# A change to a kernel

A Trainium2 kernel in raw Bass. Each change is traced through the code before it is run; then its result is given, and at the end why.

## The inputs

From the reference program:

~~~python
D_MODEL = 1024
BATCH = 1
SEQ = 256
DEPTH = 2
F32 = jnp.float32
EPS = 1e-6
MEM_LEN = 256
MAX_POS_OFFSET = 1024
SSM_WIDTH = 512
SSM_GROUP = 16
SSM_GROUPS = SSM_WIDTH // SSM_GROUP
SSM_STATE = 64
DT_MIN = 1e-3
DT_MAX = 1e-1
ATT_HEAD_DIM = 64
ATT_SLOTS = 4
DIL_PAIRS = ((128, 1), (512, 4), (2048, 16))
N_DIL = len(DIL_PAIRS)
ATT_HEADS = ATT_SLOTS * N_DIL
ATT_WIDTH = ATT_HEADS * ATT_HEAD_DIM
ATT_OUT = ATT_SLOTS * ATT_HEAD_DIM
BLOCK = 128
ROPE_THETA = 10000.0
X_HEADS = 4
X_HEAD_DIM = 128
X_WIDTH = X_HEADS * X_HEAD_DIM
N_BRANCH = 3
IN_COLS = SSM_WIDTH + 3 * ATT_WIDTH + X_WIDTH + N_BRANCH * D_MODEL
D_FF = 2816
N_EXPERTS = 8
TOP_K = 2
D_FF_EXPERT = 3584
N_DENSE = (DEPTH + 1) // 2
N_MOE = DEPTH // 2
kernel_name = 'hybrid_s5_dilated_memory_moe_block'
~~~

The reference program's inputs, by name, type and shape:

~~~text
x: float32 [1, 256, 1024]
mem: float32 [1, 256, 1024]
positions: int32 [1, 256]
norm_mix: float32 [2, 1024]
w_in: float32 [2, 1024, 6400]
ssm_a_re: float32 [2, 32, 64]
ssm_a_im: float32 [2, 32, 64]
ssm_log_dt: float32 [2, 32]
ssm_b_re: float32 [2, 32, 64, 16]
ssm_b_im: float32 [2, 32, 64, 16]
ssm_c_re: float32 [2, 32, 16, 64]
ssm_c_im: float32 [2, 32, 16, 64]
ssm_d: float32 [2, 512]
ssm_w_glu: float32 [2, 512, 1024]
w_ssm_out: float32 [2, 512, 1024]
att_q_norm: float32 [2, 64]
att_k_norm: float32 [2, 64]
w_att_out: float32 [2, 256, 1024]
norm_mem: float32 [2, 1024]
w_mem_kv: float32 [2, 1024, 1024]
mem_q_norm: float32 [2, 128]
mem_k_norm: float32 [2, 128]
w_mem_out: float32 [2, 512, 1024]
w_o: float32 [2, 1024, 1024]
norm_ffn: float32 [2, 1024]
ffn_w_gate: float32 [1, 1024, 2816]
ffn_w_up: float32 [1, 1024, 2816]
ffn_w_down: float32 [1, 2816, 1024]
moe_w_router: float32 [1, 1024, 8]
moe_w_gate: float32 [1, 8, 1024, 3584]
moe_w_up: float32 [1, 8, 1024, 3584]
moe_w_down: float32 [1, 8, 3584, 1024]
~~~

## The kernel

This version passes the check below. Parts that the changes do not touch are left out, as marked.

~~~python
import math
from contextlib import ExitStack
import numpy as np
import concourse.bass as bass
from concourse import mybir
F32 = mybir.dt.float32
F32R = mybir.dt.float32r
I32 = mybir.dt.int32
ALU = mybir.AluOpType
ACT = mybir.ActivationFunctionType
AX = mybir.AxisListType
P = 128
BANK = 512
NEG = -1e30
EPS = 1e-6
TWO_PI = 2 * math.pi
# ... lines 17 to 21 left out
def decoder_trunk(nc, x_in, mem_in, positions, norm_mix, w_in, a_re, a_im, log_dt, b_re, b_im,
# ... lines 23 to 25 left out
    _, SEQ, D = x_in.shape
    MEM = mem_in.shape[1]
    L = norm_mix.shape[0]
    C = SEQ // P
    KD = D // P
    COLS = w_in.shape[2]
    GROUPS, STATE = a_re.shape[1:]
    GCH = b_re.shape[3]
    SSM = GROUPS * GCH
    KS = SSM // P
    NJ = GROUPS * STATE // P
# ... lines 37 to 42 left out
    AW = HEADS * HD
    XD = g_mq.shape[1]
    XW = w_mem_kv.shape[2] // 2
    XH = XW // XD
    Q0, K0, V0, MQ0, GATE0 = SSM, SSM + AW, SSM + 2 * AW, SSM + 3 * AW, SSM + 3 * AW + XW
    FF = ffn_gate.shape[2]
# ... lines 49 to 52 left out
    KT = TILE // BANK
# ... lines 54 to 58 left out
    NF = FF // 256
# ... lines 60 to 66 left out
    def sem(name):
        if name not in sems:
            sems[name] = ctx.enter_context(nc.semaphore(name))
        return sems[name]
    def buffers(stack):
        return lambda name, shape, dt=F32: stack.enter_context(nc.sbuf_tensor(name, shape, dt))
    with ctx:
        sb = buffers(ctx)
        ps = ctx.enter_context(nc.psum_tensor("ps", [P, 8, BANK], F32))
        def renamed(name, shape, dt):
            with ExitStack() as place:
                return place.enter_context(nc.sbuf_tensor(name, shape, dt))
# ... lines 79 to 83 left out
        hT = sb("hT", [P, KD, SEQ])
# ... lines 85 to 89 left out
        ident = sb("ident", [P, P])
        ones = sb("ones", [P, P])
        before = sb("before", [P, P])
# ... lines 93 to 103 left out
        half_pi = sb("half_pi", [P, 1])
# ... lines 105 to 124 left out
        bT = mb("bT", [P, NJ // 4, 2, P])
        gT_lo = renamed("gT_lo", [P, KS, SEQ], F32R)
        cT = mb("cT", [P, NJ, 2, 2 * GCH])
# ... lines 128 to 130 left out
        spT = mb("spT", [P, 8, NJ])
        dt16 = mb("dt16", [NJ, 2])
# ... lines 133 to 136 left out
        scale_mq = mb("scale_mq", [P, C, XH])
        stat = mb("stat", [P, 8, 4])
# ... lines 139 to 144 stand in the diff
        sb1 = buffers(first)
        invf = sb1("invf", [P, HD // 2])
# ... lines 147 to 150 left out
        first.close()
        late = ExitStack()
        lb = buffers(late)
        squares = ExitStack()
        t1 = buffers(squares)("t1", [P, 2, C, AW])
        t2 = buffers(squares)("t2", [P, 2, C, AW])
# ... lines 157 to 196 left out
        def spread(a, axis, n):
            a = a.unsqueeze(axis)
            shape = list(a.shape)
# ... lines 200 to 206 left out
        TABLE_PIECES = ((0, 2), (2, NJ))
        def table(t, j0, j1):
            return t[:, j0:j1, :].rearrange("p j t -> p (j t)")
# ... lines 210 to 215 left out
        oT = (xT_hi[:, 0:2], xT_lo[:, 0:2])
        omem = z[:, :, MQ0:MQ0 + XW]
# ... lines 218 to 230 stand in the diff
            t = [blocks(w_mem_kv[l], KT * i, KT * i + KT, BANK * n, BANK * n + BANK)
                 for n in range(2) for i in range(2)]
# ... lines 233 to 248 left out
        def tile_uses():
            uses, col, mid = [], 0, 0
# ... lines 251 to 285 left out
        assert (SSM_COLS + 1) * BANK >= GATE0 and len(FILL) == UNITS + 2
        BATCHES = (("h", KD // 2), ("ssm", 1), ("b", 2), ("c", 2), ("u", KS // 2), ("qk", HEADS // 2), ("mem_qk", XH),
                   ("att_out", 1), ("mem_out", XH // 2), ("merged", KD // 2), ("ffn", KD // 2))
# ... lines 289 to 295 stand in the diff
        params = sem("params_loaded")
        lrates = [sem(f"layer_rates_loaded{l}") for l in range(L)]
        lparams = [sem(f"layer_params_loaded{l}") for l in range(L)]
        N_SMALL = 7
        BASE = [0, MIX_TILES + FFN_TILES]
        ctx.enter_context(nc.allow_non_contiguous_dma(reason="gains and skips by channel: small"))
# ... lines 302 to 317 stand in the diff
            def load(n, src, shift=0, blocks_=None, cols_=slice(None)):
                if n >= R:
# ... lines 320 to 325 left out
                v = ring[:, n % R, :].rearrange("p (k n) -> p k n", k=blocks_ or src.shape[1])
                sp.dma_start(v[:, :, cols_], src).then_inc(full[n % R], 16)
# ... lines 328 to 378 left out
            def moe_src(e, f, i):
                w = (moe_gate, moe_gate, moe_up, moe_up)[i]
                src = w[0].rearrange("e k n -> (e k) n")[
                    bass.ds(e * D + (i % 2) * KT * P, KT * P), bass.ds(f * BANK, BANK)]
                return src.rearrange("(k p) n -> p k n", p=P)
            def moe_down_src(e, f, i):
                src = moe_down[0].rearrange("e k n -> (e k) n")[
# ... lines 386 to 417 left out
        def _(pool):
            built = sem("pool_chain")
            n = [0]
            def chain(ins):
                n[0] += 1
                ins.then_inc(built, 1)
# ... lines 424 to 442 left out
            def rsqrt_mean(dst, src, count, of, done, eps=EPS):
                pool.wait_ge(*of)
                chain(nc.gpsimd.tensor_scalar(src, src, 1.0 / count, eps, ALU.mult, ALU.add))
                nc.gpsimd.tensor_tensor(dst, src, half_neg[:, 0:src.shape[1]], ALU.pow).then_inc(done, 1)
# ... lines 447 to 454 stand in the diff
                        for g in range(NG):
# ... lines 456 to 458 left out
                for v in range(NJ // 2):
                    w = wv[v % 2]
                    pool.wait_ge(sem("states_turned"), NJ // 2 * l + v + 1)
# ... lines 462 to 466 left out
                           (sem("mk_squared"), l + 1), sem("mk_rs"))
# ... lines 468 to 473 stand in the diff
            used = [0]
            def batch(ins, wait=None):
                if wait:
                    pe.wait_ge(*wait)
                if tr[0] >= 4:
                    pe.wait_ge(sem("transposed_used"), tr[0] - 3)
                col = 0
                for a in ins:
                    o = ps[0:a.shape[1], 4 + tr[0] % 4, col:col + a.shape[0]]
                    last = nc.tensor.transpose(o, a, ident[0:a.shape[0], 0:a.shape[0]])
                    col += a.shape[0]
                tr[0] += 1
                last.then_inc(sem("transposed"), 1)
# ... lines 487 to 501 left out
            def part(n, i, tiles, lhs, k_tile, width=BANK, between=None):
                pair = 2 * (acc[0] % 2)
                if acc[0] >= 2 and i == 0:
                    pe.wait_ge(sem("columns_used"), acc[0] - 1)
                split = len(lhs) == 2
                if split:
                    w_hi, w_lo = split_weights(n + i, width)
                else:
                    w = tile(n + i, width)
                for c in range(C):
                    for k in range(k_tile):
                        kk = i * k_tile + k
                        o, t = ps[:, pair + c, 0:width], slice(c * P, (c + 1) * P)
                        first, end = kk == 0, kk == tiles * k_tile - 1
                        if split:
                            last = split_product(o, lhs[0][:, kk, t], lhs[1][:, kk, t], w_hi[:, k, :], w_lo[:, k, :],
                                                 first, end)
                        else:
                            last = nc.tensor.matmul(o, lhs[0][:, kk, t], w[:, k, :], start=first, stop=end,
                                                    skip_group_check=True)
                    if c == 0 and between is not None:
                        between()
                if i < tiles - 1:
                    last.then_inc(sem("middle_tiles_used"), 1)
                else:
                    acc[0] += 1
                    last.then_inc(sem("columns_done"), 1)
            def columns(n, tiles, lhs, k_tile, width=BANK):
                for i in range(tiles):
                    part(n, i, tiles, lhs, k_tile, width)
# ... lines 532 to 544 left out
            def block_pairs(src, k0, k1, wait):
                for k in range(k0, k1, 2):
                    batch([src[:, c, (k + i) * P:(k + i + 1) * P] for i in range(2) for c in range(C)], wait)
            def mixer(l):
                n = BASE[l]
                if l == 0:
                    pe.wait_ge(sem("ident_ready"), 1)
                    pe.wait_ge(sem("mem_loaded"), 16)
                    for k in range(0, KD, 2):
                        batch([h[:, c, (k + i) * P:(k + i + 1) * P] for i in range(2) for c in range(C)])
                        if k == 0:
                            pe.wait_ge(sem("par_loaded"), 16 * 6)
                            nc.tensor.transpose(ps[:, 0, 0:NPAR], par_rows[:], ident[0:NPAR, 0:NPAR]).then_inc(
# ... lines 558 to 564 stand in the diff
                    else:
                        pe.wait_ge(sem("memT_scaled"), 1)
                    part(n, i, 2, memory, KT)
                block_pairs(x, 0, KD, (sem("x_loaded"), 16) if l == 0 else (sem("x_ready"), 1))
                part(n + 2, 0, 2, memory, KT)
                if l == 0:
                    coefficients()
                part(n + 2, 1, 2, memory, KT)
# ... lines 573 to 585 stand in the diff
                part(n + 2, 0, 2, (hT,), KT)
                pe.wait_ge(sem("transposed_used"), tr[0])
                def rotated_input(v):
                    if v > 0:
                        pe.wait_ge(sem("bu_used"), NJ // 2 * l + v)
                    for i in range(2):
                        j = 2 * v + i
                        o = 32 * (j % 4)
                        for r in range(2):
                            last = nc.tensor.matmul(ps[:, 4 + i, r * SEQ:(r + 1) * SEQ], bT[o:o + 32, j // 4, r, :],
                                                    uT[o:o + 32, j // 4, :], start=True, stop=True)
                    last.then_inc(sem("bu_done"), 1)
                def state_output(v):
                    pe.wait_ge(sem("states_ready"), NJ // 2 * l + v + 1)
# ... lines 600 to 617 left out
                def head_blocks(src, o, count, wait):
                    for i in range(0, count, 2):
                        batch([src[:, c, o + (i + d) * P:o + (i + d + 1) * P] for d in range(2) for c in range(C)], wait)
# ... lines 621 to 626 left out
                def scores(u):
# ... lines 628 to 635 left out
                    for g in range(NG):
                        hd = g * SLOTS + s
                        o = HD * (hd % 2)
                        bank, col = 4 + g * nk // BANK, g * nk % BANK
# ... lines 640 to 664 left out
                for s in range(UNITS + 2):
# ... lines 666 to 678 left out
                    if s < len(FILL):
# ... lines 680 to 684 left out
                        elif t == "transposes":
# ... lines 686 to 688 left out
                            for q in range(KS):
                                for c in range(C):
                                    col = (q % 2 * C + c) * P
# ... lines 692 to 724 left out
                part(n + 4, 0, 1, omT, KS, between=lambda: block_pairs(merged, 0, KT, (sem("merged_ready"), 2 * l + 1)))
                n += 5
                pe.wait_ge(sem("transposed_used"), batches_to(l, "mem_out") + 2)
# ... lines 728 to 730 left out
                pe.wait_ge(sem("transposed_used"), batches_to(l, "merged"))
                out_half_part(n, 1, 0)
                out_half_part(n, 1, 1, between=lambda: block_pairs(x, 0, KT, (sem("x_half_ready"), l + 1)))
# ... lines 734 to 738 left out
            def dense():
# ... lines 740 to 770 left out
                def step(f, shift, between=None):
# ... lines 772 to 774 left out
                    down(f, 4, shift, False, False, between)
                pe.wait_ge(sem("transposed_used"), batches_to(0, "ffn") - 2)
                hidden(0, 0, between=lambda: block_pairs(x, KT, KD, (sem("x_mixed"), 1)))
                pe.wait_ge(sem("transposed_used"), batches_to(0, "ffn"))
                hidden(1, 1)
                hidden(2, 0, bank=2)
# ... lines 781 to 787 stand in the diff
            def experts():
                pe.wait_ge(sem("router_loaded"), 16)
                for half in range(2):
                    if half == 1:
                        block_pairs(x, KT, KD, (sem("x_mixed"), 2))
                    pe.wait_ge(sem("transposed_used"), batches_to(1, "ffn") - 2 + 2 * half)
                    if half == 0:
                        pe.wait_ge(sem("columns_used"), COL_TILES * L - 1)
                    for c in range(C):
                        for k in range(half * KT, (half + 1) * KT):
                            last = nc.tensor.matmul(ps[:, LOGIT_BANKS[c], 0:NE], hT[:, k, c * P:(c + 1) * P],
# ... lines 799 to 905 left out
        def _(act):
            emptied = [0]
            cols = [0]
            def from_batch(moves):
                act.wait_ge(sem("transposed"), emptied[0] + 1)
                for dst, src, scale in moves(ps[:, 4 + emptied[0] % 4, :]):
                    last = nc.scalar.activation(dst, src, ACT.Copy, scale=scale)
                emptied[0] += 1
                last.then_inc(sem("transposed_used"), 1)
            def pairs(dst, q, gain=None):
                def moves(b):
                    if gain is None:
                        return [(dst[:, q:q + 2, :], b.rearrange("p (k t) -> p k t", k=2), 1.0)]
                    return [(dst[:, q + i, :], b[:, i * SEQ:(i + 1) * SEQ], gain(q + i)) for i in range(2)]
                return moves
            split_tiles = [0]
            def weights_high(l, count=1):
                for _ in range(count):
# ... lines 924 to 930 left out
                    nc.scalar.activation(hi_m[:, m % 2, :], ring[:, n % R, :], ACT.Copy).then_inc(
                        sem("mixer_hi_ready"), 1)
            def take_columns(dst):
                act.wait_ge(sem("columns_done"), cols[0] + 1)
                pair = 2 * (cols[0] % 2)
                for c in range(C):
                    last = nc.scalar.activation(dst[:, c, :], ps[:, pair + c, 0:dst.shape[2]], ACT.Copy,
                                                scale=rs[:, 2 + c:3 + c])
                cols[0] += 1
                last.then_inc(sem("columns_used"), 1)
            def sum_squares(slot, src, done, junk=h):
                for c in range(C):
# ... lines 943 to 952 stand in the diff
                    act.wait_ge(sem("par_ready"), 1)
                    for q in range(0, KD, 2):
# ... lines 955 to 958 left out
                        for i in range(2):
                            last = nc.scalar.activation(xT_hi[:, q + i, :], b[:, i * SEQ:(i + 1) * SEQ], ACT.Copy,
                                                        scale=gains[:, 1, 0, q + i:q + i + 1])
# ... lines 962 to 964 left out
                    for q in range(0, KD, 2):
                        act.wait_ge(sem("memT_low"), q // 2 + 1)
                        nc.scalar.activation(memT[:, q:q + 2, :], ps[:, 4 + q // 2 % 4, :].rearrange(
                            "p (k t) -> p k t", k=2), ACT.Copy).then_inc(sem("transposed_used"), 1)
                    act.wait_ge(lrates[l], 16 * 3)
                    nc.scalar.activation(dt16[:], dt16[:], ACT.Exp).then_inc(sem("dt_ready"), 1)
# ... lines 971 to 979 left out
                def input_transposed():
# ... lines 981 to 994 stand in the diff
                    nc.scalar.activation(rope[:, 0], turns[:], ACT.Sin, scale=-1.0,
# ... lines 996 to 1003 stand in the diff
                    for c in range(C):
                        last = nc.scalar.activation(kv[:, c, half * BANK:(half + 1) * BANK],
# ... lines 1006 to 1032 stand in the diff
                    for c in range(C):
                        for hd in range(heads):
                            last = nc.scalar.activation(scrap(c, hd), src[:, c, o + hd * dim:o + (hd + 1) * dim],
                                                        ACT.Square, accum_out=sums(c, hd))
                    return last
                for n in range(2, SSM_COLS + 1):
                    if n == SSM_COLS:
# ... lines 1040 to 1042 left out
                        nc.scalar.activation(flat(gT_hi), flat(gT), ACT.Copy).then_inc(sem("gT_hi_ready"), 1)
# ... lines 1044 to 1051 left out
                        nc.scalar.activation(flat(xT_hi), flat(hT), ACT.Copy).then_inc(sem("input_hi_ready"), 1)
# ... lines 1053 to 1076 left out
                for s in range(UNITS + 2):
                    if 1 <= s <= UNITS:
                        w = (4 if s > ATT_UNITS else NG * ((s - 1) // SLOTS + 1)) * P
                        act.wait_ge(sem("slot_done"), (UNITS + 2) * l + s + 1)
                        nc.scalar.activation(pT[:, 0:w], flat_banks(6, 2)[:, 0:w], ACT.Copy).then_inc(
                            sem("probsT_ready"), 1)
                    if s < ATT_UNITS:
                        w = NG * (s // SLOTS + 1) * P
                        act.wait_ge(sem("max_ready"), UNITS * l + s + 1)
                        nc.scalar.activation(pr[:, s % 2, 0:w], sc[:, s % 2, 0:w], ACT.Exp, scale=-1.0,
                                             bias=stat[:, s, 0:1], accum_out=stat[:, s, 1:2]).then_inc(
                                                 sem("probs_ready"), 1)
                    elif s < UNITS:
                        c, hd = (s - ATT_UNITS) // 2, (s - ATT_UNITS) % 2 * 2
                        act.wait_ge(sem("max_ready"), UNITS * l + s + 1)
                        for i in range(2):
                            last = nc.scalar.activation(
                                pr[:, s % 2, i * MEM:(i + 1) * MEM], ps[:, 4, i * MEM:(i + 1) * MEM], ACT.Exp,
                                scale=scale_mq[:, c, hd + i:hd + i + 1], bias=rm[:, 0, c, hd + i:hd + i + 1],
# ... lines 1096 to 1099 left out
                    if s < len(FILL):
# ... lines 1101 to 1113 left out
                        elif t == "transposes":
                            act.wait_ge(sem("columns_done"), cols[0] + 1)
                            pair = 2 * (cols[0] % 2)
                            nc.scalar.activation(flat(soT_hi), flat_banks(pair, 2), ACT.Copy).then_inc(
# ... lines 1118 to 1129 left out
                def operand_high(dst, q):
                    act.wait_ge(sem("transposed"), emptied[0] + 1)
                    b = ps[:, 4 + emptied[0] % 4, :]
                    nc.scalar.activation(dst[:, q:q + 2, :], b.rearrange("p (k t) -> p k t", k=2),
                                         ACT.Copy).then_inc(sem("xT_hi_ready"), 1)
# ... lines 1135 to 1149 left out
            def hi_part(src, src_full, m, shift, after=True, up=None):
# ... lines 1151 to 1155 left out
                nc.scalar.activation(hi[:, m % H, :], src, ACT.Copy).then_inc(sem("hi_ready"), 1)
            def dense():
# ... lines 1158 to 1161 left out
                for half in range(2):
                    act.wait_ge(sem("columns_done"), COL_TILES - 1 + half)
                    split(half, 0, False, 1)
                    for q in range(half * KT, (half + 1) * KT, 2):
                        act.wait_ge(sem("transposed"), emptied[0] + 1)
                        b = ps[:, 4 + emptied[0] % 4, :]
                        for i in range(2):
                            last = nc.scalar.activation(hT_hi[:, q + i, :], b[:, i * SEQ:(i + 1) * SEQ], ACT.Copy,
                                                        scale=gains[:, 2, 0, q + i:q + i + 1])
# ... lines 1171 to 1176 stand in the diff
                    for c in range(C):
                        o = slice(c * 256, (c + 1) * 256)
                        last = nc.scalar.activation(gate_act[:, o], ps[:, bank + c, 0:256], ACT.Silu,
                                                    scale=rs[:, 2 + c:3 + c])
                    last.then_inc(sem("silu_done"), 1)
                def act_hi(f, dst=aT_hi, bank=2):
                    act.wait_ge(sem("actT_done"), f)
                    nc.scalar.activation(dst[:, 0:BANK], ps[:, bank, :], ACT.Copy).then_inc(sem("aT_hi_ready"), 1)
# ... lines 1185 to 1193 left out
                split(2, 0, False, 1)
                act.wait_ge(sem("x_rs"), 2)
# ... lines 1196 to 1205 stand in the diff
                split(FFN_TILES - 2, 0)
                act.wait_ge(sem("act_ready"), NF - 1)
                silu(3 * NF - 2)
                split(FFN_TILES - 1, 0)
                act_hi(NF, end_hi)
# ... lines 1211 to 1213 left out
            def experts():
# ... lines 1215 to 1231 left out
                def gathered_high(count, half):
                    k = slice(half * KT, (half + 1) * KT)
                    act.wait_ge(sem("xe_scaled"), 2 * count - 1 + half)
                    nc.scalar.activation(xe_hi[:, k], xe[:, k], ACT.Copy).then_inc(sem("xe_hi_ready"), 1)
                def expert(e, gathers, last_one):
# ... lines 1237 to 1244 left out
                    def act_hi(a, down_done, dst=aT_hi):
                        act.wait_ge(sem("actT_done"), a)
                        act.wait_ge(sem("split_used"), down_done)
                        nc.scalar.activation(dst[:, 0:BANK], ps[:, 2, :], ACT.Copy).then_inc(sem("aT_hi_ready"), 1)
# ... lines 1249 to 1293 left out
        def _(dve):
# ... lines 1295 to 1310 left out
            def weights_low(l, count=1):
                for _ in range(count):
                    m = split_tiles[0]
                    split_tiles[0] += 1
                    n = BASE[l] + SPLIT[m - l * len(SPLIT)]
                    dve.wait_ge(sem("mixer_hi_ready"), m + 1)
                    V.tensor_tensor(ring_lo[:, n % R, :], ring[:, n % R, :], hi_m[:, m % 2, :].bitcast(F32),
                                    ALU.subtract).then_inc(sem("mixer_lo_ready"), 1)
            operands = [0]
            def operand_low(dst, k0, k1, batch):
                for q in range(k0, k1, 2):
# ... lines 1322 to 1324 left out
                    V.tensor_tensor(dst[1][:, q:q + 2, :], b.rearrange("p (k t) -> p k t", k=2),
                                    dst[0][:, q:q + 2, :].bitcast(F32), ALU.subtract).then_inc(
# ... lines 1327 to 1349 left out
            def constants():
                dve.wait_ge(sem("consts_ready"), 1)
                V.tensor_copy(ramp[:], ramp_i[:])
                for c in range(C):
                    for i, g in enumerate((1, 2)):
# ... lines 1355 to 1357 left out
            def rotary_angles():
                dve.wait_ge(sem("pos_loaded"), 16)
                chain(V.tensor_copy(pos[:], pos_i[:]))
                for c in range(C):
                    last = V.tensor_scalar(turns[:, c, :], invf[:], pos[:, c:c + 1], None, ALU.mult)
# ... lines 1363 to 1373 stand in the diff
                for i in range(2):
# ... lines 1375 to 1389 stand in the diff
                chain(V.tensor_scalar(s[:, 5, :], s[:, 5, :], 1.0, None, ALU.subtract))
# ... lines 1391 to 1398 left out
                chain(V.tensor_tensor(s[:, 0, :], s[:, 0, :], s[:, 1, :], ALU.add))
# ... lines 1400 to 1412 stand in the diff
                    for g in range(2):
                        rows = slice(g * STATE, (g + 1) * STATE)
                        last = V.tensor_tensor(b_bar[rows, r, :, g * GCH:(g + 1) * GCH], b_tmp[rows], b_tmp2[rows], op)
# ... lines 1416 to 1442 stand in the diff
                    if v < 2:
                        dve.wait_ge(sem("rotation_ready"), 2 * l + v + 1)
                    cos, sin = costab[:, j:j + 2, :], sintab[:, j:j + 2, :]
                    bu = ps[:, 4:6, :].rearrange("p j (r t) -> p j r t", r=2)
                    dve.wait_ge(sem("bu_done"), NJ // 2 * l + v + 1)
# ... lines 1448 to 1450 left out
                    dve.wait_ge(sem("bu_used"), NJ // 2 * l + v + 1)
                    w = wv[v % 2]
                    if v >= 2:
                        dve.wait_ge(sem("y_done"), NJ // 2 * l + v - 1)
                    V.tensor_tensor(w[:, :, 0, :], wa[:, :, 0, :], wb[:, :, 1, :], ALU.add)
                    chain(V.tensor_tensor(w[:, :, 1, :], wa[:, :, 1, :], wb[:, :, 0, :], ALU.subtract))
                    if v > 0:
                        dve.wait_ge(sem("states_ready"), NJ // 2 * l + v)
# ... lines 1459 to 1468 left out
            def skip_path(l, q):
                dve.wait_ge(sem("y_done"), NJ // 2 * l + 2 * q + 2)
# ... lines 1471 to 1475 left out
            def attention_inputs(l):
                if l == 0:
                    dve.wait_ge(sem("rope_ready"), 1)
# ... lines 1479 to 1574 left out
            def gated(b, half):
# ... lines 1576 to 1578 left out
                dst = merged[:, :, half * BANK:(half + 1) * BANK] if b == 0 else g
# ... lines 1580 to 1635 left out
            def dense():
# ... lines 1637 to 1671 left out
                step(1, 0, True)
                dve.wait_ge(sem("memory_hi_ready"), 1)
# ... lines 1674 to 1681 stand in the diff
                split(FFN_TILES - 1, 0)
                act_low(NF, end_hi, end_lo)
                weights_low(1, 2)
# ... lines 1685 to 1688 left out
                last.then_inc(sem("x_ready"), 1)
                dve.wait_ge(sem("x_ready"), 1)
# ... lines 1691 to 1847 left out
def kernel(**inputs):
# ... lines 1849 to 1858 left out
    shape = inputs["x"].shape
# ... lines 1860 to 1863 left out
~~~

## The check

Each version is built for the chip and then run in the instruction-level simulator with its race detector on. The run must end, and the outputs must be finite and agree with the reference within bounds. A version can fail by a data race, a semaphore race, a deadlock, NaN or inf, wrong values, a read of memory that it has not written, or a refusal by the build. The simulator fills memory that was never written with NaN and refuses most reads of bytes that still belong to an earlier tile. The race detector takes semaphore waits and drains, with what follows from them, as order. Queue order serves between TensorE's matmuls and transposes, except in the row-tile case below; on another engine it does not order a compute instruction's write after an earlier compute instruction's read, whatever the distance. It also counts as data races, when nothing orders them, two engines on one PSUM bank and 32-partition quadrant, reads included; two matmuls from different row tiles of one tiling mode into one bank and quadrant; and two Pool instructions in which different Q7 cores both read or both write the same 16 partitions, the cores being counted from each operand's start partition. A wait on an engine's compute instruction covers its earlier compute instructions. Most reads of SBUF or PSUM bytes last written under another tensor's name are refused, padding included.

## Change 1, to the kernel above

~~~diff
--- before.py
+++ after.py
@@ -139,6 +139,15 @@
         early = ExitStack()
         eb = buffers(early)
         costab = eb("costab", [P, NJ, SEQ])
+        ahead = ExitStack()
+        ab = buffers(ahead)
+        sp16_next = ab("sp16_next", [NJ, 12, P])
+        b_raw_next = ab("b_raw_next", [P, 2, NJ, GCH])
+        b_bar_next = ab("b_bar_next", [P, 2, NJ, 2 * GCH])
+        b_tmp_next = ab("b_tmp_next", [P, NJ, GCH])
+        b_tmp2_next = ab("b_tmp2_next", [P, NJ, GCH])
+        c_raw_next = ab("c_raw_next", [P, 2, 4, P])
+        ahead.close()
         sintab = eb("sintab", [P, NJ, SEQ])
         early.close()
         first = ExitStack()
@@ -218,13 +227,13 @@
         omT = (xT_hi[:, KT:KT + XH], xT_lo[:, KT:KT + XH])
         sig = z[:, :, K0:K0 + SSM]
         merged = h
-        b_raw = z[:, 1, GATE0:GATE0 + 2 * NJ * GCH].rearrange("p (r j c) -> p r j c", r=2, j=NJ)
-        b_bar = z[:, 1, GATE0 + 512:GATE0 + 512 + 2 * NJ * 2 * GCH].rearrange(
-            "p (r j c) -> p r j c", r=2, j=NJ)
-        b_tmp = z[:, 0, GATE0 + 1024:GATE0 + 1024 + NJ * GCH].rearrange("p (j c) -> p j c", j=NJ)
-        b_tmp2 = z[:, 0, GATE0 + 1280:GATE0 + 1280 + NJ * GCH].rearrange("p (j c) -> p j c", j=NJ)
-        sp16 = z[0:NJ, 0, GATE0 + 1536:GATE0 + 1536 + 12 * P].rearrange("j (i s) -> j i s", i=12)
-        c_raw = z[:, 0, GATE0:GATE0 + 2 * 4 * P].rearrange("p (r q s) -> p r q s", r=2, q=4)
+        b_raws = (z[:, 1, GATE0:GATE0 + 2 * NJ * GCH].rearrange("p (r j c) -> p r j c", r=2, j=NJ), b_raw_next[:])
+        b_bars = (z[:, 1, GATE0 + 512:GATE0 + 512 + 2 * NJ * 2 * GCH].rearrange(
+            "p (r j c) -> p r j c", r=2, j=NJ), b_bar_next[:])
+        b_tmps = (z[:, 0, GATE0 + 1024:GATE0 + 1024 + NJ * GCH].rearrange("p (j c) -> p j c", j=NJ), b_tmp_next[:])
+        b_tmps2 = (z[:, 0, GATE0 + 1280:GATE0 + 1280 + NJ * GCH].rearrange("p (j c) -> p j c", j=NJ), b_tmp2_next[:])
+        sp16s = (z[0:NJ, 0, GATE0 + 1536:GATE0 + 1536 + 12 * P].rearrange("j (i s) -> j i s", i=12), sp16_next[:])
+        c_raws = (z[:, 0, GATE0:GATE0 + 2 * 4 * P].rearrange("p (r q s) -> p r q s", r=2, q=4), c_raw_next[:])
         def blocks(w, k0, k1, n0, n1):
             return w[k0 * P:k1 * P, n0:n1].rearrange("(k p) n -> p k n", p=P)
         def mix_tiles(l):
@@ -289,7 +298,7 @@
         def batches_to(l, name):
             n = KD // 2 + l * sum(b for _, b in BATCHES)
             for key, b in BATCHES:
-                n += b
+                n += 0 if l > 0 and key in ("ssm", "b", "c") else b
                 if key == name:
                     return n
         full_e = [sem(f"expert_tile_arrived_{r}") for r in range(RM)]
@@ -302,16 +311,16 @@
         block = ctx.enter_context(nc.Block())
         def load_rates(queue, l):
             rates = lrates[l]
-            queue.dma_start(sp16[:, 0, :], a_re[l].rearrange("(j g) p -> j (g p)", g=2)).then_inc(rates, 16)
-            queue.dma_start(sp16[:, 1, :], a_im[l].rearrange("(j g) p -> j (g p)", g=2)).then_inc(rates, 16)
+            queue.dma_start(sp16s[l][:, 0, :], a_re[l].rearrange("(j g) p -> j (g p)", g=2)).then_inc(rates, 16)
+            queue.dma_start(sp16s[l][:, 1, :], a_im[l].rearrange("(j g) p -> j (g p)", g=2)).then_inc(rates, 16)
             queue.dma_start(dt16[:], log_dt[l].rearrange("(j g) -> j g", g=2)).then_inc(rates, 16)
         def load_matrices(queue, l):
             s = lparams[l]
             for r, w in enumerate((b_re, b_im)):
-                queue.dma_start(b_raw[:, r], w[l].rearrange("(j g) p c -> (g p) j c", g=2)).then_inc(s, 16)
+                queue.dma_start(b_raws[l][:, r], w[l].rearrange("(j g) p c -> (g p) j c", g=2)).then_inc(s, 16)
             for r, w in enumerate((c_re, c_im)):
                 for half in range(2):
-                    queue.dma_start(c_raw[:, r, :, half * STATE:(half + 1) * STATE],
+                    queue.dma_start(c_raws[l][:, r, :, half * STATE:(half + 1) * STATE],
                                    w[l].rearrange("(q g) c p -> (g c) q p", q=4)).then_inc(s, 16)
         @block.sync
         def _(sp):
@@ -447,8 +456,6 @@
             rsqrt_mean(rs[:, 0:C], ss[:, 0:C], D, (sem("mem_squared"), 1), sem("mem_rs"))
             for l in range(L):
                 rsqrt_mean(rs[:, 2:2 + C], ss[:, 2:2 + C], D, (sem("x_squared"), 2 * l + 1), sem("x_rs"))
-                if l > 0:
-                    load_matrices(nc.gpsimd, l)
                 if l == 0:
                     pool.wait_ge(sem("grid_ready"), 1)
                     for c in range(C):
@@ -468,6 +475,8 @@
                 rsqrt_mean(flat(scale_mq), rm[:, 0].rearrange("p c h -> p (c h)"), 1, (sem("mq_squared"), l + 1),
                            sem("mq_rs"), XD * EPS)
                 rsqrt_mean(rs[:, 2:2 + C], ss[:, 2:2 + C], D, (sem("x_squared"), 2 * l + 2), sem("x_rs"))
+                if l == 0:
+                    load_matrices(nc.gpsimd, 1)
         @block.tensor
         def _(pe):
             tr = [0]
@@ -558,7 +567,7 @@
                                 sem("par_transposed"), 1)
                     pe.wait_ge(sem("par_ready"), 1)
                 def coefficients():
-                    batch([sp16[:, i, :] for i in (6, 7, 10, 11, 2, 3)], (sem("ssm_params"), l + 1))
+                    batch([sp16s[0][:, i, :] for i in (6, 7, 10, 11, 2, 3)], (sem("ssm_params"), 1))
                 for i in range(2):
                     if l == 0:
                         pe.wait_ge(sem("memT_low"), 2 * i + 2)
@@ -573,13 +582,13 @@
                 n += KV_TILES
                 pe.wait_ge(sem("transposed_used"), batches_to(l, "h"))
                 n_in = n
-                part(n, 0, 2, (hT,), KT, between=None if l == 0 else coefficients)
-                part(n, 1, 2, (hT,), KT)
-                for r in range(2):
-                    batch([b_bar[:, r, 4 * q:4 * q + 4, :].rearrange("p j c -> p (j c)") for q in range(4)],
-                          (sem("b_bar_ready"), l + 1))
-                for r in range(2):
-                    batch([c_raw[:, r, q, :] for q in range(4)])
+                columns(n, 2, (hT,), KT)
+                if l == 0:
+                    for r in range(2):
+                        batch([b_bars[0][:, r, 4 * q:4 * q + 4, :].rearrange("p j c -> p (j c)") for q in range(4)],
+                              (sem("b_bar_ready"), 1))
+                    for r in range(2):
+                        batch([c_raws[0][:, r, q, :] for q in range(4)])
                 pe.wait_ge(sem("columns_used"), acc[0])
                 for q in range(0, KS, 2):
                     batch([z[:, c, (q + i) * P:(q + i + 1) * P] for i in range(2) for c in range(C)])
@@ -781,7 +790,26 @@
                 act_transposes(1, 0)
                 hidden(3, 1, bank=2)
                 down(1, 4, 0, True, False)
-                with pe.Fori(2, NF - 1) as f:
+                next_batches = [0]
+                def next_batch(ins, wait):
+                    pe.wait_ge(*wait)
+                    if next_batches[0]:
+                        pe.wait_ge(sem("next_batch_used"), next_batches[0])
+                    col = 0
+                    for a in ins:
+                        last = nc.tensor.transpose(ps[0:a.shape[1], 3, col:col + a.shape[0]], a,
+                                                   ident[0:a.shape[0], 0:a.shape[0]])
+                        col += a.shape[0]
+                    next_batches[0] += 1
+                    last.then_inc(sem("next_batch_done"), 1)
+                for f in range(2, NF - 1):
+                    if f in (3, 5):
+                        next_batch([c_raws[1][:, (f - 3) // 2, q, :] for q in range(4)], (lparams[1], 16 * 6))
+                    if f == 4:
+                        next_batch([sp16s[1][:, i, :] for i in (6, 7, 10, 11, 2, 3)], (sem("ssm_params"), 2))
+                    if f in (6, 7):
+                        next_batch([b_bars[1][:, f - 6, 4 * q:4 * q + 4, :].rearrange("p j c -> p (j c)")
+                                    for q in range(4)], (sem("b_bar_ready"), 2))
                     step(f, 3 * (f - 1))
                 step(NF - 1, 3 * (NF - 2), NF)
                 down(NF, FFN_TILES - 1, 0, False, True, lhs=(end_hi, end_lo))
@@ -943,10 +971,29 @@
                     last = nc.scalar.activation(junk[:, c, 0:D], src[:, c, :], ACT.Square,
                                                 accum_out=ss[:, slot + c:slot + c + 1])
                 last.then_inc(sem(done), 1)
+            def state_steps(l):
+                s = sp16s[l]
+                act.wait_ge(sem("angle_ready"), l + 1)
+                nc.scalar.activation(s[:, 6, :], s[:, 2, :], ACT.Exp)
+                nc.scalar.activation(s[:, 5, :], s[:, 9, :], ACT.Sin, scale=-1.0, bias=half_pi[0:NJ, :])
+                nc.scalar.activation(s[:, 8, :], s[:, 4, :], ACT.Sin).then_inc(sem("step_ready"), 1)
+            def coefficients_moves(b):
+                return [(spT[:, 0:6, :], b[:, 0:6 * NJ].rearrange("p (i j) -> p i j", i=6), 1.0)]
+            def input_matrix_moves(r, b):
+                return [(bT[:, :, r, :], b.rearrange("p (q s) -> p q s", q=4), 1.0)]
+            def output_matrix_moves(r, b):
+                v = b.rearrange("p (j g c) -> p j g c", g=2, c=GCH)
+                return [(cT[g * STATE:(g + 1) * STATE, :, r, g * GCH:(g + 1) * GCH],
+                         v[g * STATE:(g + 1) * STATE, :, g, :], 1.0 - 2.0 * r) for g in range(2)]
+            def tables(l):
+                for piece, (j0, j1) in enumerate(TABLE_PIECES):
+                    act.wait_ge(sem("phase_ready"), 2 * l + piece + 1)
+                    nc.scalar.activation(table(sintab, j0, j1), table(sintab, j0, j1), ACT.Sin, scale=TWO_PI)
+                    nc.scalar.activation(table(costab, j0, j1), table(costab, j0, j1), ACT.Sin, scale=-TWO_PI,
+                                         bias=half_pi[:]).then_inc(sem("rotation_ready"), 1)
             def mixer(l):
                 if l > 0:
                     act.wait_ge(sem("x_ready"), l)
-                    load_rates(nc.scalar, l)
                 if l == 0:
                     act.wait_ge(sem("par_transposed"), 1)
                     nc.scalar.activation(par[:], ps[:, 0, 0:NPAR], ACT.Copy).then_inc(sem("par_ready"), 1)
@@ -981,14 +1028,10 @@
                     for q in range(0, KD, 2):
                         from_batch(pairs(hT, q, lambda k: gains[:, 0, l, k:k + 1]))
                 if l > 0:
-                    act.wait_ge(lrates[l], 16 * 3)
-                    nc.scalar.activation(dt16[:], dt16[:], ACT.Exp).then_inc(sem("dt_ready"), 1)
                     weights_high(l)
                     input_transposed()
-                act.wait_ge(sem("angle_ready"), l + 1)
-                nc.scalar.activation(sp16[:, 6, :], sp16[:, 2, :], ACT.Exp)
-                nc.scalar.activation(sp16[:, 5, :], sp16[:, 9, :], ACT.Sin, scale=-1.0, bias=half_pi[0:NJ, :])
-                nc.scalar.activation(sp16[:, 8, :], sp16[:, 4, :], ACT.Sin).then_inc(sem("step_ready"), 1)
+                else:
+                    state_steps(l)
                 if l == 0:
                     act.wait_ge(sem("rope_angle_ready"), 1)
                     nc.scalar.activation(rope[:, 1], ang[:], ACT.Sin)
@@ -996,8 +1039,6 @@
                                          bias=half_pi[:]).then_inc(sem("rope_ready"), 1)
                     weights_high(l)
                     input_transposed()
-                def state_coefficients():
-                    from_batch(lambda b: [(spT[:, 0:6, :], b[:, 0:6 * NJ].rearrange("p (i j) -> p i j", i=6), 1.0)])
                 act.wait_ge(sem("mem_rs"), 1)
                 for half in range(2):
                     act.wait_ge(sem("columns_done"), cols[0] + 1)
@@ -1006,27 +1047,22 @@
                                                     ps[:, 2 * (cols[0] % 2) + c, :], ACT.Copy, scale=rs[:, c:c + 1])
                     cols[0] += 1
                     last.then_inc(sem("columns_used"), 1)
-                    if half == l:
-                        state_coefficients()
+                    if half == 0 and l == 0:
+                        from_batch(coefficients_moves)
+                if l > 0:
+                    tables(l)
                 act.wait_ge(sem("x_rs"), 2 * l + 1)
                 take_columns(z[:, :, 0:BANK])
-                for r in range(2):
-                    from_batch(lambda b: [(bT[:, :, r, :], b.rearrange("p (q s) -> p q s", q=4), 1.0)])
-                for r in range(2):
-                    def moves(b):
-                        v = b.rearrange("p (j g c) -> p j g c", g=2, c=GCH)
-                        return [(cT[g * STATE:(g + 1) * STATE, :, r, g * GCH:(g + 1) * GCH],
-                                 v[g * STATE:(g + 1) * STATE, :, g, :], 1.0 - 2.0 * r) for g in range(2)]
-                    if r == 0:
-                        act.wait_ge(sem("cT_zero"), l + 1)
-                    from_batch(moves)
+                if l == 0:
+                    for r in range(2):
+                        from_batch(lambda b: input_matrix_moves(r, b))
+                    act.wait_ge(sem("cT_zero"), 1)
+                    for r in range(2):
+                        from_batch(lambda b: output_matrix_moves(r, b))
                 for q in range(0, KS, 2):
                     from_batch(pairs(uT, q))
-                for piece, (j0, j1) in enumerate(TABLE_PIECES):
-                    act.wait_ge(sem("phase_ready"), 2 * l + piece + 1)
-                    nc.scalar.activation(table(sintab, j0, j1), table(sintab, j0, j1), ACT.Sin, scale=TWO_PI)
-                    nc.scalar.activation(table(costab, j0, j1), table(costab, j0, j1), ACT.Sin, scale=-TWO_PI,
-                                         bias=half_pi[:]).then_inc(sem("rotation_ready"), 1)
+                if l == 0:
+                    tables(l)
                 take_columns(z[:, :, BANK:2 * BANK])
                 def head_squares(src, o, dim, heads, sums, scrap):
                     act.wait_ge(sem("columns_used"), cols[0])
@@ -1171,6 +1207,7 @@
                         last.then_inc(sem("hT_hi_ready"), 1)
                         emptied[0] += 1
                 act.wait_ge(sem("x_mixed"), 1)
+                load_rates(nc.scalar, 1)
                 sum_squares(2, x, "x_squared")
                 def silu(gate_done, bank=0):
                     act.wait_ge(sem("split_used"), gate_done)
@@ -1196,10 +1233,28 @@
                 silu(2)
                 split(3, 0, pair=2)
                 step(1, 0, True)
+                act.wait_ge(lrates[1], 16 * 3)
+                nc.scalar.activation(dt16[:], dt16[:], ACT.Exp).then_inc(sem("dt_ready"), 1)
                 for k in range(KD):
                     last = nc.scalar.activation(xT_hi[:, k, :], memT[:, k, :], ACT.Copy, scale=gains[:, 1, 1, k:k + 1])
                 last.then_inc(sem("memory_hi_ready"), 1)
-                with act.Fori(2, NF - 1) as f:
+                next_batches = [0]
+                def from_next_batch(moves):
+                    next_batches[0] += 1
+                    act.wait_ge(sem("next_batch_done"), next_batches[0])
+                    for dst, src, scale in moves(ps[:, 3, :]):
+                        last = nc.scalar.activation(dst, src, ACT.Copy, scale=scale)
+                    last.then_inc(sem("next_batch_used"), 1)
+                for f in range(2, NF - 1):
+                    if f == 3:
+                        state_steps(1)
+                        act.wait_ge(sem("cT_zero"), 2)
+                    if f in (3, 5):
+                        from_next_batch(lambda b: output_matrix_moves((f - 3) // 2, b))
+                    if f == 4:
+                        from_next_batch(coefficients_moves)
+                    if f in (6, 7):
+                        from_next_batch(lambda b: input_matrix_moves(f - 6, b))
                     step(f, f - 1)
                 act.wait_ge(sem("split_used"), 3 * NF - 4)
                 act_hi(NF - 1)
@@ -1363,11 +1418,8 @@
                 chain(last)
                 chain(V.tensor_copy(ang[:], turns[:]))
                 reduce_angle(ang[:], turns[:], ang[:]).then_inc(sem("rope_angle_ready"), 1)
-            def ssm_setup(l):
-                s = sp16
-                if l > 0:
-                    dve.wait_ge(sem("x_ready"), l)
-                    weights_low(l)
+            def state_rates(l):
+                s = sp16s[l]
                 dve.wait_ge(lrates[l], 16 * 3)
                 dve.wait_ge(sem("dt_ready"), l + 1)
                 dt = spread(dt16[:], 2, STATE)
@@ -1375,15 +1427,12 @@
                     last = V.tensor_tensor(s[:, 2 + i, :].rearrange("j (g p) -> j g p", g=2),
                                            s[:, i, :].rearrange("j (g p) -> j g p", g=2), dt, ALU.mult)
                 chain(last)
-                if l > 0:
-                    weights_low(l)
                 reduce_angle(s[:, 4, :], s[:, 9, :], s[:, 3, :]).then_inc(sem("angle_ready"), 1)
                 chain(V.tensor_scalar(s[:, 10, :], s[:, 4, :], 1 / TWO_PI, None, ALU.mult))
                 chain(V.tensor_scalar(s[:, 11, :], s[:, 10, :], ROUND_FINE, None, ALU.add))
                 chain(V.tensor_scalar(s[:, 11, :], s[:, 11, :], ROUND_FINE, None, ALU.subtract))
-                if l == 0:
-                    rotary_angles()
-                    weights_low(l)
+            def state_coefficients(l):
+                s = sp16s[l]
                 dve.wait_ge(sem("step_ready"), l + 1)
                 V.tensor_tensor(s[:, 8, :], s[:, 8, :], s[:, 6, :], ALU.mult)
                 chain(V.tensor_tensor(s[:, 5, :], s[:, 5, :], s[:, 6, :], ALU.mult))
@@ -1400,13 +1449,17 @@
                 chain(V.reciprocal(s[:, 0, :], s[:, 0, :]))
                 V.tensor_tensor(s[:, 2, :], s[:, 2, :], s[:, 0, :], ALU.mult)
                 V.tensor_tensor(s[:, 3, :], s[:, 3, :], s[:, 0, :], ALU.mult).then_inc(sem("ssm_params"), 1)
+            def state_zeros(l):
+                V.memset(b_bars[l], 0.0)
+                V.memset(cT[:], 0.0).then_inc(sem("cT_zero"), 1)
+            def state_matrices(l):
                 if l == 0:
-                    weights_low(l)
-                V.memset(b_bar, 0.0)
-                V.memset(cT[:], 0.0).then_inc(sem("cT_zero"), 1)
-                dve.wait_ge(sem("transposed_used"), batches_to(l, "ssm"))
+                    dve.wait_ge(sem("transposed_used"), batches_to(l, "ssm"))
+                else:
+                    dve.wait_ge(sem("next_batch_used"), 2)
                 dve.wait_ge(lparams[l], 16 * 6)
                 f_re, f_im = spread(spT[:, 4, :], 2, GCH), spread(spT[:, 5, :], 2, GCH)
+                b_raw, b_bar, b_tmp, b_tmp2 = b_raws[l], b_bars[l], b_tmps[l], b_tmps2[l]
                 for r, (p, q, op) in enumerate(((f_re, f_im, ALU.subtract), (f_im, f_re, ALU.add))):
                     V.tensor_tensor(b_tmp, b_raw[:, 0], p, ALU.mult)
                     chain(V.tensor_tensor(b_tmp2, b_raw[:, 1], q, ALU.mult))
@@ -1416,27 +1469,46 @@
                     chain(last)
                 last = V.memset(stat[:, 0, 3:4], 0.0)
                 last.then_inc(sem("b_bar_ready"), 1)
-                if l == 0:
-                    dve.wait_ge(sem("rope_ready"), 1)
+            def table_turns():
                 for j in range(NJ):
                     last = V.tensor_scalar(costab[:, j, :], ramp[:], spT[:, 2, j:j + 1], ROUND, ALU.mult, ALU.add)
                 chain(last)
                 chain(V.tensor_scalar(flat(costab), flat(costab), ROUND, None, ALU.subtract))
+            def table_coarse():
                 for j in range(NJ):
                     last = V.scalar_tensor_tensor(out=sintab[:, j, :], in0=ramp[:], scalar=spT[:, 3, j:j + 1],
                                                   in1=costab[:, j, :], op0=ALU.mult, op1=ALU.subtract)
                 V.tensor_tensor(spT[:, 6, :], spT[:, 2, :], spT[:, 3, :], ALU.subtract)
                 chain(last)
                 chain(V.memset(stat[:, 0, 3:4], 0.0))
+            def table_fine():
                 for j in range(NJ):
                     last = V.scalar_tensor_tensor(out=sintab[:, j, :], in0=ramp[:], scalar=spT[:, 6, j:j + 1],
                                                   in1=sintab[:, j, :], op0=ALU.mult, op1=ALU.add)
                 chain(last)
+            def table_folds():
                 for j0, j1 in TABLE_PIECES:
                     s_ = table(sintab, j0, j1)
                     chain(V.tensor_scalar(s_, s_, 0.4999999, -0.4999999, ALU.min, ALU.max))
                     V.scalar_tensor_tensor(out=table(costab, j0, j1), in0=s_, scalar=-1.0, in1=s_,
                                            op0=ALU.mult, op1=ALU.max).then_inc(sem("phase_ready"), 1)
+            def ssm_setup(l):
+                if l > 0:
+                    dve.wait_ge(sem("x_ready"), l)
+                    weights_low(l, 2)
+                    return
+                state_rates(l)
+                rotary_angles()
+                weights_low(l)
+                state_coefficients(l)
+                weights_low(l)
+                state_zeros(l)
+                state_matrices(l)
+                dve.wait_ge(sem("rope_ready"), 1)
+                table_turns()
+                table_coarse()
+                table_fine()
+                table_folds()
             def ssm(l):
                 for v in range(NJ // 2):
                     j = 2 * v
@@ -1674,8 +1746,23 @@
                 for q in range(0, KD, 2):
                     last = memory_low(1, q)
                 last.then_inc(sem("memT_scaled"), 1)
-                with dve.Fori(2, NF - 1) as f:
+                state_rates(1)
+                for f in range(2, NF - 1):
                     step(f, f - 1)
+                    if f == 2:
+                        state_zeros(1)
+                        state_coefficients(1)
+                    elif f == 4:
+                        state_matrices(1)
+                    elif f == 5:
+                        table_turns()
+                    elif f == 7:
+                        dve.wait_ge(sem("next_batch_done"), 5)
+                        table_coarse()
+                    elif f == 8:
+                        table_fine()
+                    elif f == 9:
+                        table_folds()
                 act_low(NF - 1)
                 split(FFN_TILES - 2, 0)
                 dense_product(NF, 3 * NF - 2)
~~~

### Trace

1. Hunks in order.
- Allocation: six `*_next` tensors are placed after `costab` and freed before `sintab`.
- Views: each of `b_raw`, `b_bar`, `b_tmp`, `b_tmp2`, `sp16` and `c_raw` becomes a pair indexed by layer.
- `batches_to`: "ssm", "b" and "c" count zero for layer 1.
- `load_rates` and `load_matrices` index the pairs. Pool issues the layer 1 matrices after the second `x_rs`.
- PE: the layer 1 mixer loses five batches. The dense loop becomes a Python range with five `next_batch` calls into bank 3.
- ACT: helpers are split out. `load_rates(1)` moves after `x_mixed`; the dt exp, `state_steps(1)` and five copies move into dense; `tables(1)` follows the memory columns.
- DVE: setup is split, and the layer 1 parts run around dense steps 2 to 9.

2. Sizes, with NJ = 32*64/128 = 16. `costab` is 16*256*4 = 16384 bytes and `sintab` the same. The six new tensors take 6144 + 2048 + 4096 + 1024 + 1024 + 4096 = 18432. Relative to `costab`, they cover 16384 to 34816 and `sintab` covers 16384 to 32768. Half of `c_raw_next` therefore lies beyond `sintab`, on whatever late buffer sits there. `t1` and `t2` (12288 each) end at 24576. What occupies the rest, and whether dense uses it, is in left-out lines. No collision is shown.

3. Is every new name written before it is read? `sp16_next` rows 0 and 1 come from DMA. Row 2 onward come from DVE and ACT before use, as the unchanged arithmetic requires. `c_raw_next` gets both halves for both r. `b_raw_next` gets both r. `b_bar_next` is zeroed by `V.memset(b_bars[l], 0.0)` and then filled. The temporaries are written before `b_bar`. All these accesses use their own names, and the tables use `sintab`.

4. DMA timing. ACT issues `load_rates(1)` after `x_mixed` 1, which is past layer 0 attention and scan. `dt16` was last read in layer 0 by DVE. ACT waits `lrates[1]` at 48 before the exp, and DVE waits both `lrates` 48 and `dt_ready` 2. Pool waits `x_squared` 2 before its matrix loads. Users wait `lparams[1]` at 96, which is six DMAs of 16, the full count the Trainium skill's DMA page demands.

5. Can the handshakes in dense deadlock? DVE's `state_rates(1)` needs ACT's dt exp, placed before the ACT loop, and gives `angle_ready` 2. After DVE step 2 comes `state_zeros(1)` (`cT_zero` 2), then a wait for `step_ready` 2. ACT at f=3 does `state_steps(1)` first and only then waits `cT_zero` 2, so neither blocks the other. PE at f=3 needs only the DMAs and gives `next_batch_done` 1; ACT gives used 1. At f=4 PE waits `ssm_params` 2, produced before DVE step 3, and used 1; ACT gives used 2. DVE after step 4 waits used 2 and gives `b_bar_ready` 2. PE f=5 waits used 2, f=6 waits used 3 and `b_bar_ready` 2, and f=7 waits used 4. ACT answers each before its own step of that number. DVE after step 7 waits done 5, issued by PE before its step 7. No printed cycle exists; the step bodies are left out, but steps 1 and NF-1 already take Python integers.

6. Data order of the five batches. PE sends C r=0, coefficients, C r=1, B r=0, B r=1. ACT uses indices (3-3)//2 = 0, coefficients, (5-3)//2 = 1, then 0 and 1. They match. The lambdas run immediately, so no late binding of f arises.

7. Is bank 3 free? Default `silu` reads banks 0 and 1, `act_hi` reads bank 2, and the only printed users of banks 2 and 3 together in `dense` are `hidden(2, 0, bank=2)` and `hidden(3, 1, bank=2)` at start-up. The first new batch comes at f=3, after PE step 2, whose transposes need the product of that start-up unit. The exact wait is left out. Each next write waits for the preceding ACT copy. Later layer 1 columns write bank 3 after PE has waited on later ACT work. A bank 3 transpose leaves the zero regions of open groups elsewhere alone, as the Trainium skill's PSUM page says.

8. Does `sintab` overwrite live data? `table_coarse` starts after done 5, so PE has read all of `sp16_next`, `b_bar_next` and `c_raw_next`. ACT's reads of `sp16_next` precede `step_ready` 2, already waited. DVE's reads of `b_raw_next` and the temporaries are followed by `chain(last)`. This closes.

9. `costab` at f=5 reads `spT` rows 2 and 3, copied by ACT at used 2, which DVE waited in `state_matrices`. `cT` and `bT` are rewritten after layer 0's scan; dense cannot begin before PE finished it. PE reads them in layer 1 after waiting on `transposed_used` values that ACT posts later than the five copies. `tables(1)` waits `phase_ready` 3 and 4, both reached at f=9, and `rotation_ready` keeps its count of two per layer.

10. Batch counts. Layer 1 goes from 32 to 27 batches, and `batches_to` drops the same 5; layer 0's sum in `l * sum(...)` stays whole. PE's `tr` and ACT's `emptied` both skip five, so their banks agree. But 5 is not a multiple of 4, so layer 1's banks rotate. Layer 0's `att_out` is batch 4+4+1+2+2+2+6+4 = 25, bank 5. In layer 1 it is now 32+4+2+6+4+... counted as 4+32+4+2+6+4 = 52, bank 4; before it was 57, bank 5. Memory scores live in bank 4 (`ps[:, 4, i * MEM:...]`). Whether that batch is issued while those scores are live is in left-out lines. Before `rotated_input`, `pe.wait_ge(sem("transposed_used"), tr[0])` makes rotation harmless. Logit banks are waited through `columns_used`, suggesting banks below 4, but the constant is not printed.

11. Weight splitting: `weights_low(l, 2)` replaces two single calls, and ACT's `weights_high(l)` stays once at that place. The removed `rope_ready` wait was for layer 0 only and is kept there. PE's `columns(n, 2, ...)` equals the two `part` calls without `coefficients`.

12. Weighing: all printed handshakes, names and counts close. The riskiest new access is `table_coarse` writing `sintab` over the staging tensors, closed by `dve.wait_ge(sem("next_batch_done"), 5)`. The remaining risks are the rotated layer 1 transpose banks and the late buffers under `costab` and `c_raw_next`; either could show as a race. The forecast is a pass, with moderate confidence.

Verdict before the run: it passes the check (chance of passing: 60 in 100).

### Result

The version passed the check. It also gave the right result on a Trainium2 chip.

## Why change 1 passed

A near version failed with a data race:

~~~text
RaceCondition: Single-core race (core 0)
WRITE(sintab) without proper synchronization with prior op READ(b_bar_next) which is PE instruction #1638, but this WRITE is only synchronized with PE instructions through #1613.
Prior Instruction I-2786 :  PE Matmult wait:S[next_batch_used]>=4 out=[dt.float32@ps_set+1536:[[4096, 128], [1, 128]]] in=[dt.float32@ident_set:[[128, 128], [1, 128]], dt.float32@b_bar_next_set+512:[[1024, 128], [1, 128]]] start_tensor_calc=True stop_tensor_calc=True is_transpose=True tile_size=(128, 128) tile_position=(0, 0) 
[cut]
~~~

From that version to this one:

~~~diff
--- before.py
+++ after.py
@@ -1757,9 +1757,10 @@
                     elif f == 5:
                         table_turns()
-                    elif f == 6:
+                    elif f == 7:
+                        dve.wait_ge(sem("next_batch_done"), 5)
                         table_coarse()
-                    elif f == 7:
+                    elif f == 8:
                         table_fine()
-                    elif f == 8:
+                    elif f == 9:
                         table_folds()
                 act_low(NF - 1)
~~~

`sintab` starts where the staging tensors start, so writing it too early destroys operands TensorE still has to read. `sp16_next` takes 6144 bytes and `b_raw_next` 2048, so `b_bar_next` lies 8192 to 12288 bytes into the 16384-byte `sintab`.

The last reader is the fifth `next_batch`, at `f` = 7, which transposes `b_bars[1]` with r = 1. `dve.wait_ge(sem("next_batch_done"), 5)` holds `table_coarse()` until it finishes. TensorE makes five increments (`f` = 3, 4, 5, 6, 7), and a wait on an engine's compute instruction covers its earlier compute instructions.

The near version ran `table_coarse()` after step 6 without that wait. Its message names WRITE(sintab) against PE #1638, while that write was ordered only through #1613. I-2786 waits for `next_batch_used` at 4 and reads `b_bar_next_set+512`. Element 512 is 16 * 32, the start of r = 1, so this is a transpose of the fifth batch.

The deciding rule, from the check and the message, is that a write on one engine needs a semaphore path from another engine's earlier read. The Trainium skill also calls the engines independent and unsynchronised access a hazard. The near version on a chip: not run.

The trace in hindsight. The forecast was right. Step 8 decided it, closing the `sintab` overwrite with `next_batch_done` 5; step 2 had computed the overlap correctly.

Step 9 is false where it says "`costab` at f=5 reads `spT` rows 2 and 3": `table_turns` reads only row 2. Row 3 is read by `table_coarse` and the subtract, at `f` = 7.

Steps 2, 7 and 10 rested on left-out lines for the late buffers, the release of bank 3 and the rotated batch banks. The simulator pass shows no race there on this program, and the chip run gave the right result. Step 8 did not test the first DMAs into the staging bytes against layer 0's reads of `sintab`; the pass covers that in the simulator.

To carry over. When staging tensors share bytes with a table written later, find the last read of every staging tensor on each engine, and check that the table's writer waits for a count which includes that read.
